# Diffusion-transformer layer with differential attention, latent attention and gated feed-forward

A Trainium2 kernel in Tile, and a series of changes to it. Each change is traced through the code, then its result is given.

The startup loads x as eight blocks of 128 rows, sums their squares on ACT and DVE, and forms column sums on PE against `ones` to get `rstd`. In parallel, the conditioning vector is contracted with `w_first`, two weight tiles per block, and `ada_columns` writes the resulting shift and scale into `modA`. `scale` and `shift_low` then write the normalised input as a high and a low part, `hH` and `hL`, which `group` multiplies into seven PSUM banks for the low-rank projections. Later phases run both attentions from an operation list ordered by `schedule`, then the feed-forward layer, with intermediate results spilled to DRAM. Inside `tc.manual_schedule` the named engines keep the code's order, and generated semaphores and slot releases order everything between engines and DMAs.

## The inputs

The reference program's inputs, by name, type and shape:

~~~text
x: float32 [1, 1024, 1024]
c: float32 [1, 1024]
ctx: float32 [1, 256, 1024]
c_ctx: float32 [1024]
w_ada: float32 [1, 1024, 6144]
b_ada: float32 [1, 6144]
w_in: float32 [1, 1024, 1952]
q_a_norm: float32 [1, 256]
kv_a_norm: float32 [1, 128]
w_q_up: float32 [1, 256, 768]
w_kv_up: float32 [1, 128, 1024]
diff_lambda: float32 [1, 4, 64]
diff_subln: float32 [1, 128]
w_out: float32 [1, 1024, 1024]
w_ffn_in: float32 [1, 1024, 5632]
w_ffn_out: float32 [1, 2816, 1024]
final_norm: float32 [1024]
~~~

## The kernel

This version passes the check below. Parts that the changes do not touch are left out, as marked.

~~~python
from contextlib import ExitStack
import numpy as np
import concourse.bass as bass
import concourse.tile as tile
from concourse import mybir
from concourse.masks import make_identity
from concourse._compat import with_exitstack
F32 = mybir.dt.float32
F32R = mybir.dt.float32r
AF = mybir.ActivationFunctionType
ALU = mybir.AluOpType
AX = mybir.AxisListType
PSUM = bass.MemoryType.PSUM
DRAM = bass.MemoryType.DRAM
P = 128
D = 1024
KD = D // P
NL = 1024
NC = 256
NT = NL + NC
HA = 4
HB = 8
QRANK = 256
KVRANK = 128
HID = 2816
FIRST = 2
SUM_MOD = (7, 0, 1), (7, 1, 0)
NJ = HID // P
GRID_W = 64
UPS = 4, 2
ENGINES = {mybir.EngineType.PE, mybir.EngineType.Activation, mybir.EngineType.DVE, mybir.EngineType.Pool}
EPS = 1e-6
LAM_INIT = 0.2
SCALE_A = 64 ** -0.5
SCALE_B = 96 ** -0.5
SLICES = ((0, 512), (512, 512), (1024, 256))
class Op:
    def __init__(self, engine, time, deps, prio, name, args):
        self.engine, self.time, self.prio, self.name, self.args = engine, time, prio, name, args
        self.deps = [d for d in deps if d is not None]
def schedule(ops, near=0.0):
# ... lines 42 to 46 left out
    def put(o):
        at = max((d.end + (0.06 if d.engine == o.engine else 0.22) for d in o.deps), default=0.0)
        ready.setdefault(o.engine, []).append((at, o))
# ... lines 50 to 52 left out
    while True:
        best = None
        for engine, waiting in ready.items():
            if waiting:
                f = free.get(engine, 0.0)
                soon = max(f, min(at for at, _ in waiting)) + near
                at, o = min((w for w in waiting if w[0] <= soon), key=lambda w: (w[1].prio, w[1].index))
                if best is None or max(f, at) < best[0]:
                    best = max(f, at), at, o
# ... lines 62 to 71 left out
PRIO = {'up': 9.7602, 'mod': -16.2433, 'sum_mod': -28.9039, 'TA': 4.3985, 'TB': 8.0341, 'lagA': 0.7749, 'lagB': 0.8936, 'near': 0.1269, 'Alatent0': -30.3466, 'Acontext': -13.9011, 'Alatent1': 7.0835, 'Amax_latent0': -5.541, 'Amax_context': -35.7654, 'Amax_latent1': -2.7267, 'Aexp0': -17.7871, 'Aexp1': 10.5797, 'Atranspose': 2.8018, 'Ahigh': -1.3379, 'Alow': 60.6189, 'Asum': 9.2393, 'Blatent0': 4.1956, 'Bcontext': 6.5453, 'Blatent1': 8.176, 'Bmax_latent0': 2.8184, 'Bmax_context': -35.8831, 'Bmax_latent1': 7.658, 'Bexp0': 32.9397, 'Bexp1': 14.8502, 'Btranspose': -4.6752, 'Bhigh': -25.4229, 'Blow': -2.2578, 'Bsum': 5.8057, 'factor': -30.7948, 'weigh': -14.4586, 'combine': -16.1753, 'inverse': 0.7428, 'normalise': -15.6487, 'square': -9.3928, 'diagonal': -2.1563, 'load': 0, 'out': 48.8141}
def attention_graph(prio=PRIO):
    ops = []
    base = [0.0]
    def op(engine, time, deps, name, *args, kind=None, late=0.0):
        o = Op(engine, time, deps, base[0] + late + prio[kind or name], name, args)
        ops.append(o)
        return o
    slots, order = {}, {}
    def slot(tag, bufs):
        got = slots.setdefault(tag, [])
        return got[-bufs] if len(got) >= bufs else None
# ... lines 84 to 86 left out
    T = []
# ... lines 88 to 152 left out
    def cat(n, deps, to):
        h = op("ACT", 0.62, deps, "cat_high", *n, kind="Bhigh", late=5.0)
        to.extend([h, op("DVE", 0.9, [h], "cat_low", *n, kind="Blow", late=5.0)])
# ... lines 156 to 162 left out
    def spread(h, qh, root):
        s = after("T", op("PE", 0.86, [root] + T[-2], "spread", h, qh, kind="diagonal"))
        a = op("DVE", 0.66, [s], "apply", h, qh, kind="diagonal")
        T.append([a])
        spreads.append(s)
# ... lines 168 to 180 left out
    def sum_mod(v):
        s = after("T", op("PE", 1.75, [mods[v]] + T[-2], "sum_mod", v, kind="sum_mod"))
        T.append([op("DVE", 0.1, [s], "keep_mod", v, kind="sum_mod")])
# ... lines 184 to 198 left out
    for i, (u, qh, j) in enumerate(units):
        A = u < HA
# ... lines 201 to 260 left out
def tile_hybrid_diffattn_mla_dit_layer(
    ctx: ExitStack,
    tc: tile.TileContext,
    xT: bass.AP,
# ... lines 265 to 278 left out
):
    nc = tc.nc
    ACT, DVE, POOL, PE = nc.scalar, nc.vector, nc.gpsimd, nc.tensor
    dma = nc.sync.dma_start
    def pool(stack, name, side=None, space=None, bufs=1):
        kw = {}
        if side:
            kw["side"] = side
        if space is not None:
            kw["space"] = space
        if space is not DRAM:
            kw["reuse_waits"] = "tile"
        return stack.enter_context(tc.tile_pool(name=name, bufs=bufs, **kw))
    def f32(ap):
        return ap.bitcast(F32)
    def split(hi, lo, src, scale=None, act_hi=True, lo_eng=None):
        if scale is None:
            if act_hi:
                ACT.activation(hi, src, AF.Copy)
            else:
                DVE.tensor_copy(hi, src)
            (lo_eng or DVE).tensor_tensor(lo, src, f32(hi), ALU.subtract)
        else:
            ACT.activation(hi, src, AF.Copy, scale=scale)
            DVE.scalar_tensor_tensor(lo, src, scale, f32(hi), ALU.mult, ALU.subtract)
    const = pool(ctx, "const")
    pe = ExitStack()
    early = pool(pe, "early", side="right")
    ring = pool(ctx, "ring")
    dram = pool(ctx, "dram", space=DRAM)
    ident = const.tile([P, P], F32, name="ident")
    make_identity(nc, ident)
    ones = const.tile([P, P], F32, name="ones")
    POOL.memset(ones, 1.0)
    eps = const.tile([P, 1], F32, name="eps")
    POOL.memset(eps, EPS)
    modA = early.tile([P, 16, 2], F32, name="modA")
    modF = const.tile([P, 32], F32, name="modF")
    scF = const.tile([P, 8], F32, name="scF")
    bT = early.tile([P, 48], F32, name="bT")
    qgain = const.tile([P, 2], F32, name="qgain")
    kvgain = const.tile([P, 1], F32, name="kvgain")
    subln = const.tile([P, 1], F32, name="subln")
    fnorm = const.tile([P, 8], F32, name="fnorm")
    nlam = const.tile([P, 1], F32, name="nlam")
    l1st = early.tile([P, HA * 8], F32, name="l1st")
    cT = early.tile([P, 16], F32, name="cT")
    QA = [dram.tile([2, P, NL], F32, name=f"QA{h}") for h in range(HA)]
    KA = [dram.tile([2, P, NT], F32, name=f"KA{h}") for h in range(HA)]
    VA = [dram.tile([10, P, 256], F32, name=f"VA{h}") for h in range(HA)]
    QB = [dram.tile([2, P, NL], F32, name=f"QB{h}") for h in range(HB // 2)]
    QRD = dram.tile([2, HB * 32, NL], F32, name="QRD")
    KB = [dram.tile([2, P, NT], F32, name=f"KB{h}") for h in range(HB // 2)]
    KRD = dram.tile([2, 32, NT], F32, name="KRD")
    LOW = dram.tile([2, 2, P, NL], F32, name="LOW")
    VB = dram.tile([10, P, HB * 128], F32, name="VB")
    nlD = dram.tile([D, NL], F32, name="nlD")
    hidD = dram.tile([NJ, P, NL], F32, name="hidD")
    def fetch_w(src, width, kk=8):
        wf = ring.tile([P, 8, P], F32, tag="wf", name="wf", bufs=2)
        wh = ring.tile([P, 8, P], F32R, tag="wh", name="wh", bufs=3)
        wl = ring.tile([P, 8, P], F32R, tag="wl", name="wl", bufs=3)
        wf, wh, wl = (t[:, :kk, :width] for t in (wf, wh, wl))
        dma(wf, src)
        return wh, wl, wf
    def load_w(src, width, kk=8):
        wh, wl, wf = fetch_w(src, width, kk)
        split(wh, wl, wf)
        return wh, wl
    def mm3(ps, wh, wl, xh, xl, kk, start=True, stop=True):
        n = 3 * kk
        i = 0
        for k in range(kk):
            for a, b in ((wh, xh), (wh, xl), (wl, xh)):
                PE.matmul(ps, a(k), b(k), start=start and i == 0, stop=stop and i == n - 1)
                i += 1
    def column_sums(ps, sq, n, first=True, last=True):
        for t in range(n // P):
            PE.matmul(ps[:, 2 * t:2 * t + 2], sq[:, t * P:(t + 1) * P], ones[:, 0:2], start=first, stop=last)
    def inverse_rms(rs, ps, count):
        ACT.activation(rs, ps.rearrange("p (t j) -> p t j", j=2)[:, :, 0], AF.Sqrt, bias=eps, scale=1.0 / count)
        DVE.reciprocal(rs, rs)
    def spread(ps, rs, n):
        for t in range(n // P):
            PE.matmul(ps[:, t * P:(t + 1) * P], rs[:, t:t + 1].to_broadcast([P, P]), ident, start=True, stop=True)
    def win_cols(c0, m):
        return w_in[:, c0 * KD:(c0 + m) * KD].rearrange("p (k c) -> p k c", k=KD)
    p1 = ExitStack()
    p2 = ExitStack()
    hpool = pool(p1, "hpool", side="right")
    hH = hpool.tile([P, KD, NT], F32R, name="hH")
    hL = hpool.tile([P, KD, NT], F32R, name="hL")
    mmp = pool(p2, "mm", space=PSUM)
    def mm_tile():
        return mmp.tile([P, 512], F32, tag="mm", name="mm", bufs=8)
    def h_parts(t0, n):
        return lambda k: hH[:, k, t0:t0 + n], lambda k: hL[:, k, t0:t0 + n]
    st = ExitStack()
    sp = pool(st, "startup")
    ct = sp.tile([16, P], F32, name="ct")
    dma(ct, cc.rearrange("(c p) -> c p", p=P))
    x = sp.tile([P, KD, NT], F32, name="x")
    def part_tile(tag):
        return sp.tile([P, KD, P], F32R, tag=tag, name=tag, bufs=4)
    def room(tag, n):
        return f32(part_tile(tag)).rearrange("p a b -> p (a b)")[:, 0:n]
    pieces = slice(0, 512), slice(512, NT)
    acc = [room("wal", 512), room("wal", 768)]
    sqs = [room("wah", 512), room("wah", 768)]
    small = room("wal", 512)
    smalls = small[0:60, 384:512]
    lp = small[:, 0:256].rearrange("p (a b) -> p a b", b=64)
    pr = small[:, 256:384].rearrange("p (a b) -> p a b", b=64)
    def load_x(k):
        dma(x[:, k, :], xT[k * P:(k + 1) * P, :])
    def load_ada(k):
        was = []
        for i in range(2):
            was.append(sp.tile([P, KD, P], F32, tag="wa", name="wa", bufs=3))
            dma(was[i].rearrange("p r c -> p (r c)"), w_first[k][:, i * D:(i + 1) * D])
        return was
    def split_ada(wa, between=None):
        wah, wal = ([part_tile(tag) for i in range(2)] for tag in ("wah", "wal"))
        for i in range(2):
            ACT.activation(wah[i], wa[i], AF.Copy)
        for i in range(2):
            DVE.tensor_tensor(wal[i], wa[i], f32(wah[i]), ALU.subtract)
            if i == 0 and between:
                between()
        return wah, wal
    def mix_cols(i):
        return win_cols(1536 + (256, 0, 128)[i], P)
    st.enter_context(tc.manual_schedule(engines=ENGINES))
    load_x(0)
    load_x(1)
    was = [load_ada(0)]
    dma(smalls, vecs.rearrange("(c p) -> c p", p=P))
    dma(lp, diff_lambda.rearrange("a b -> (a b)").partition_broadcast(P))
    mixw = []
    for k in range(2, KD, 2):
        load_x(k)
        load_x(k + 1)
        if k < KD - 2:
            mixw.append(fetch_w(mix_cols(k // 2 - 1), P))
    was.append(load_ada(1))
    wkr = sp.tile([P, KD, 32], F32, name="wkr")
    ACT.activation(ct, ct, AF.Silu)
    ctp = mm_tile()
    PE.transpose(ctp[:, 0:16], ct, ident[0:16, 0:16])
    DVE.tensor_copy(cT, ctp[:, 0:16])
    c4 = sp.tile([P, KD, 4], F32R, name="c4")
    cv = cT.rearrange("p (j r) -> p r j", j=2)
    split(c4[:, :, 0:2], c4[:, :, 2:4], cv, act_hi=False)
    sel = sp.tile([4, 2], F32, name="sel")
    for i in range(2):
        DVE.tensor_tensor(sel[:, i:i + 1], ident[0:4, i:i + 1], ident[0:4, i + 2:i + 3], ALU.add)
    def ada_whole(k):
        for i in range(2):
            for r in range(KD):
                PE.matmul(adp[0:2, i * P:(i + 1) * P], cv[:, r, :], was[k][i][:, r, :], start=r == 0, stop=r == KD - 1)
    def ada_parts(w):
        for i in range(2):
            for n, p in enumerate(w):
                for r in range(KD):
                    PE.matmul(adp[0:4, i * P:(i + 1) * P], c4[:, r, :], p[i][:, r, :], start=r + n == 0, stop=r == KD - 1 and n == 1)
    def ada_row(m):
        row = sp.tile([4, 256], F32, tag="row", name="row", bufs=1)[0:m]
        ACT.activation(row, adp[0:m, 0:256], AF.Copy)
        return row, sel if m == 4 else ident[0:2, 0:2]
    def ada_turn(row, sel):
        for i in range(2):
            PE.matmul(adp[:, 256 + 2 * i:258 + 2 * i], row[:, i * P:(i + 1) * P], sel, start=True, stop=True)
    def ada_columns(k):
        for i in range(2):
            DVE.tensor_scalar(modA[:, 8 * i + k, :], adp[:, 256 + 2 * i:258 + 2 * i], bT[:, 8 * i + k:8 * i + k + 1],
                              float(i), ALU.add, ALU.add)
    def scale(k):
        for j, (t0, n) in ((0, (0, 512)), (0, (512, 512)), (1, (1024, 256))):
            sl = slice(t0, t0 + n)
            sh, sc, t = modA[:, k, j:j + 1], modA[:, 8 + k, j:j + 1], x[:, k, sl]
            DVE.scalar_tensor_tensor(t, t, sc, rstd[:, sl], ALU.mult, ALU.mult)
            ACT.activation(hH[:, k, sl], t, AF.Identity, bias=sh)
    def shift_low(k):
        for j, (t0, n) in ((0, (0, 1024)), (1, (1024, 256))):
            sl = slice(t0, t0 + n)
            DVE.scalar_tensor_tensor(hL[:, k, sl], x[:, k, sl], modA[:, k, j:j + 1], f32(hH[:, k, sl]),
                                     ALU.add, ALU.subtract)
    warm = mm_tile()
    adp = mm_tile()
    for k in range(KD):
        for sq, to, sl in zip(sqs, acc, pieces):
            sq = sq if k else to
            ACT.activation(sq, x[:, k, sl], AF.Square)
            if k:
                DVE.tensor_tensor(to, to, sq, ALU.add)
        if k == 2:
            btp = mm_tile()
# ... lines 476 to 482 left out
            s2 = const.tile([P, 2], F32, name="s2")
            DVE.tensor_reduce(s2, pr, AX.X, ALU.add)
            ACT.activation(nlam, eps, AF.Sqrt)
        if k == 3:
            ada_whole(0)
        if k == 6:
            row = ada_row(2)
        if k in (5, 6):
            split(*mixw[k - 5])
        if k >= KD - 3:
            for t0 in (0, 512):
                PE.matmul(warm, ones, x[:, k, t0:t0 + 512], start=True, stop=True)
    ada_turn(*row)
    rstd = sp.tile([P, NT], F32, name="rstd")
    rsc = sp.tile([P, 10], F32, name="rsc")
    msp = mm_tile()
    column_sums(msp, acc[0], 512)
    column_sums(msp[:, 8:], acc[1], 768)
    inverse_rms(rsc, msp[:, 0:20], D)
    ada_columns(0)
    for i, (t0, n) in enumerate(SLICES):
        rb = mm_tile()
        spread(rb, rsc[:, t0 // P:], n)
        ACT.activation(rstd[:, t0:t0 + n], rb[:, :n], AF.Copy)
    low = [(0, i) for i in range(3)] + [(1, i) for i in range(2)] + [(2, i) for i in range(2)]
    lows = [mm_tile() for _ in low]
    scale(0)
    mixw.append(fetch_w(mix_cols(2), P))
    was.append(load_ada(2))
    dma(wkr, win_cols(1920, 32))
    ada_whole(1)
    row = ada_row(2)
    shift_low(0)
    split(*mixw[2])
    wads = {}
    wk2 = const.tile([P, KD, 64], F32R, name="wk2")
    def group(k, part, which=low):
        for ps, (b, i) in zip(lows[low.index(which[0]):], which):
            t0, n = SLICES[i]
            x_ = h_parts(t0, n)[part]
            for w in range(2 - part):
                PE.matmul(ps[:, :n], mixw[b][w][:, k, :], x_(k), start=k == 0 and part == 0 and w == 0,
                          stop=k == KD - 1 and part == 1)
    group(0, 0, low[:5])
    ada_turn(*row)
    for k in range(KD):
        if k + 3 < KD:
            was.append(load_ada(k + 3))
        if k + 1 < KD:
            ada_columns(k + 1)
            scale(k + 1)
        low_part = (lambda: shift_low(k + 1)) if k + 1 < KD else None
        if k + 3 < KD:
            wads[k + 3] = split_ada(was[k + 3], low_part)
        elif low_part:
            low_part()
        if k == 4:
            split(wk2[:, :, 0:32], wk2[:, :, 32:64], wkr)
        if k:
            group(k, 0)
        else:
            group(0, 1, low[:5])
            group(0, 0, low[5:])
        if k + 2 < KD:
            if k:
                ada_parts(wads[k + 2])
            else:
                ada_whole(2)
            row = ada_row(4 if k else 2)
        group(k, 1, low if k else low[5:])
        if k + 2 < KD:
            ada_turn(*row)
    st.close()
    p2.enter_context(tc.manual_schedule(engines={mybir.EngineType.PE}))
    stg = pool(p2, "stg", side="right")
    def stage(name, dt=F32, bufs=2):
        return stg.tile([P, 512], dt, tag=name, name=name, bufs=bufs)
    def proj(wh, wl, m, t0, n):
        ps = mm_tile()[:m, :n]
        mm3(ps, lambda k: wh[:, k, :], lambda k: wl[:, k, :], *h_parts(t0, n), KD)
        return ps
    cos = stg.tile([P, NL], F32, tag="cos", name="cosB", bufs=1)
    sin = stg.tile([P, NL], F32, tag="sin", name="sinB", bufs=1)
    dma(cos, ropeB[0])
    dma(sin, ropeB[1])
    def rope(ps, m, t0, n, cos, sin, mask):
# ... lines 569 to 574 left out
        return t1
    def spill(src, m, n, dst_hi, dst_lo, scale=None):
        h, l = stage("sth", F32R)[:m, :n], stage("stl", F32R)[:m, :n]
        split(h, l, src, scale)
        dma(dst_hi, f32(h))
        dma(dst_lo, f32(l))
    SHUF_A = [(i + 16) % 32 for i in range(32)]
    SHUF_B = [(i // 16) * 16 + (i + 8) % 16 for i in range(32)]
# ... lines 583 to 592 left out
    def mod_row(piece, k):
        wa = stage("wa2", bufs=3)
        dma(wa, w_ada[k * P:(k + 1) * P, piece * 512:piece * 512 + 512])
        if k == 0:
            maccs[piece] = stage("macc")
        to = wa if k else maccs[piece]
        POOL.tensor_scalar(to, wa, cT[:, k:k + 1], 1.0, ALU.mult, ALU.mult)
        if k:
            POOL.tensor_tensor(maccs[piece], maccs[piece], wa, ALU.add)
    def mod_sum(piece):
        ps = mm_tile()
        column_sums(ps, maccs[piece], 512)
        DVE.tensor_tensor(modF[:, piece * 4:piece * 4 + 4],
                          ps[:, 0:8].rearrange("p (c j) -> p c j", j=2)[:, :, 0],
                          bT[:, 16 + piece * 4:20 + piece * 4], ALU.add)
    def mod_step(n):
        for _ in range(min(n, len(rows_left))):
# ... lines 610 to 613 left out
            if k == KD - 1:
                sums_left.append(piece)
    stB = ExitStack()
    bp = pool(stB, "bpool")
    wqH = bp.tile([P, 2, 384], F32R, name="wqH")
    wqL = bp.tile([P, 2, 384], F32R, name="wqL")
    wkH = bp.tile([P, 1024], F32R, name="wkH")
    wkL = bp.tile([P, 1024], F32R, name="wkL")
    raws, sqs = {}, {}
    for j, (ps, (b, i)) in enumerate(zip(lows, low)):
        n = SLICES[i][1]
        raws[b, i] = bp.tile([P, n], F32, name=f"raw{b}{i}")
        tag = ("nh0", "nl0", "nh1", "nl1", "nh2", "nl2")[j] if j < 6 else None
        sqs[b, i] = (bp.tile([P, 512], F32, tag=tag, name="sq", bufs=1) if tag else stage("sh"))[:, :n]
        ACT.activation(raws[b, i], ps[:, :n], AF.Copy)
        ACT.activation(sqs[b, i], ps[:, :n], AF.Square)
    rsq = const.tile([P, 8], F32, name="rsq")
    rskv = const.tile([P, 10], F32, name="rskv")
    def low_stats():
        ps = mm_tile()
        for i in range(3):
            column_sums(ps[:, i * 8:], sqs[0, i], SLICES[i][1])
        for i in range(2):
            for t in range(4):
                for b in (1, 2):
                    PE.matmul(ps[:, 20 + i * 8 + 2 * t:22 + i * 8 + 2 * t], sqs[b, i][:, t * P:(t + 1) * P],
                              ones[:, 0:2], start=b == 1, stop=b == 2)
        inverse_rms(rskv, ps[:, 0:20], KVRANK)
        inverse_rms(rsq, ps[:, 20:36], QRANK)
    def up_weights():
        for k in range(2):
            wf = ring.tile([P, 8, P], F32, tag="wf", name="wf", bufs=2).rearrange("p a b -> p (a b)")[:, 0:384]
            dma(wf[:, 0:P], w_q_up[k * P:(k + 1) * P, 0:P])
            dma(wf[:, P:3 * P], w_q_up[k * P:(k + 1) * P, 512:768])
            split(wqH[:, k, :], wqL[:, k, :], wf)
        wf = ring.tile([P, 8, P], F32, tag="wf", name="wf", bufs=2).rearrange("p a b -> p (a b)")
        dma(wf, w_kv_up)
        split(wkH, wkL, wf)
    def low_norm(i, bs, gain, box):
        def run():
            t0, n = SLICES[i]
            ps = mm_tile()
            spread(ps, (rsq if bs[0] else rskv)[:, t0 // P:], n)
            for b in bs:
                r = raws[b, i]
                DVE.scalar_tensor_tensor(r, r, gain[:, b - bs[0]:b - bs[0] + 1], ps[:, :n], ALU.mult, ALU.mult)
                h = bp.tile([P, 512], F32R, tag=f"nh{b}", name="nh", bufs=1)[:, :n]
                l = bp.tile([P, 512], F32R, tag=f"nl{b}", name="nl", bufs=1)[:, :n]
                split(h, l, r)
                if b:
                    dma(LOW[b - 1, 0, :, t0:t0 + n], f32(h))
# ... lines 665 to 667 left out
    def up_tasks(i):
        t0, n = SLICES[i]
        tsl = slice(t0, t0 + n)
        cn, kn = [], []
        got = [low_norm(i, (0,), kvgain, kn)]
        def qn(b):
            ps = mm_tile()
            mm3(ps, lambda k: wqH[:, k, b * P:(b + 1) * P], lambda k: wqL[:, k, b * P:(b + 1) * P],
                lambda k: cn[k][0], lambda k: cn[k][1], 2)
            if b == 0:
                spill(ps, P, n, QB[0][0, :, tsl], QB[0][1, :, tsl])
# ... lines 679 to 681 left out
        def kn_(b):
            ps = mm_tile()[:, :n]
            mm3(ps, lambda k: wkH[:, b * P:(b + 1) * P], lambda k: wkL[:, b * P:(b + 1) * P],
                lambda k: kn[0][0], lambda k: kn[0][1], 1)
            spill(ps, P, n, KB[b][0, :, tsl], KB[b][1, :, tsl])
        def vn(t):
            ps = mm_tile()
            tt = slice(t * P, (t + 1) * P)
            mm3(ps, lambda k: kn[0][0][:, tt], lambda k: kn[0][1][:, tt],
                lambda k: wkH[:, 512:1024], lambda k: wkL[:, 512:1024], 1)
            vst = stg.tile([P, 1024], F32R, tag="vst", name="vst", bufs=3)
            v4 = vst.rearrange("p (h b c) -> p h b c", b=4, c=64)
            p4 = ps.rearrange("p (h b c) -> p h b c", b=2, c=64)
            ACT.activation(v4[:, :, 0::3, :], p4, AF.Copy)
            DVE.tensor_tensor(v4[:, :, 1:3, :], p4, f32(v4[:, :, 0::3, :]), ALU.subtract)
            dma(VB[t0 // P + t], f32(vst))
# ... lines 698 to 710 left out
    def next_weights():
        if bases:
            ahead.append(load_w(win_cols(bases.pop(0), P), P))
# ... lines 714 to 731 left out
    def v_out(h, t0, n, v):
# ... lines 733 to 735 left out
        vst = stg.tile([P, 1024], F32R, tag="vst", name="vst", bufs=3)
# ... lines 737 to 759 left out
    def load_kv(u, n):
        p = at0 if n % 2 else at
        kt = p.tile([P, 2, NT], F32R, tag="kt", name="kt", bufs=1)
        vt = p.tile([P, 10, 256], F32R, tag="vt", name="vt", bufs=1)
# ... lines 764 to 771 left out
    def load_q(u, qh, n):
        qt = (at0 if n % 2 else at).tile([P, 2, 2, 512], F32R, tag="qt", name="qt", bufs=1)
# ... lines 774 to 779 left out
    def load_rope(u, qh, j):
        qr = at0.tile([P, 512], F32R, tag="qr", name="qr", bufs=2)
# ... lines 782 to 785 left out
    cos = stg.tile([P, NL], F32, tag="cos", name="cosA", bufs=1)
    sin = stg.tile([P, NL], F32, tag="sin", name="sinA", bufs=1)
# ... lines 788 to 791 left out
    for which, dst in ((0, KA), (1, QA)):
        for h in range(HA):
# ... lines 794 to 811 left out
            if h == 1:
# ... lines 813 to 816 left out
                else:
                    kv[HA] = load_kv(HA, 1)
                    KR = at0.tile([P, NT], F32R, name="KRt")
# ... lines 820 to 826 left out
    for k in range(2):
        wf, wh, wl = (ring.tile([P, 8, P], dt, tag=t, name=t, bufs=m).rearrange("p a b -> p (a b)")[:, :512]
# ... lines 829 to 841 left out
    S = lps.tile([P, 2 * NT], F32, name="S")
# ... lines 843 to 848 left out
    SEG = (((1024, 1024, 256), (0, 0, 512), (512, 512, 512)),
           ((1280, 0, 256), (1536, 256, 512), (2048, 768, 512)))
    BANKS = ({0, 1}, {3, 4})
    class Attention:
        def __init__(self):
# ... lines 854 to 857 left out
            self.ms = at.tile([P, HA * 8], F32, name="ms")
            room = [ring.tile([P, 8, P], F32R, tag=t, name="stage", bufs=3) for t in ("wh", "wl")]
            room += [ring.tile([P, 8, P], F32, tag="wf", name="stage", bufs=2).bitcast(F32R) for i in range(2)]
            self.stage = [t.rearrange("p a b -> p (a b)") for t in room]
            self.cn, self.o = {}, {}
        def stats(self, n):
            if n not in self.s:
                self.s[n] = [at.tile([P, 2], F32, tag=tag, name=tag, bufs=6) for tag in ("nm", "nmc", "ls")]
            return self.s[n]
        def load_kv(self, u, n):
            if n > 1:
                self.kv[u] = load_kv(u, n)
        def load_q(self, u, qh, n):
            if n > 1:
                self.qd[u, qh] = load_q(u, qh, n)
        def load_rope(self, u, qh, j):
            if (u, qh, j) not in self.qr:
                self.qr[u, qh, j] = load_rope(u, qh, j)
        def load_low(self, i):
            for k in range(2):
                for s in range(2):
                    t = self.cn[i, k, s] = lat.tile([P, 512], F32R, name=f"cn{i}{k}{s}")
                    dma(f32(t), LOW[k, s, :, i * 512:i * 512 + 512])
        def up(self, i, b):
            self.T["u", i, b] = lps.tile([P, 512], F32, tag="T", name="T", bufs=2)
            mm3(self.T["u", i, b], *(lambda k, s=s: ups[k][s][:, b * P:(b + 1) * P] for s in range(2)),
                *(lambda k, s=s: self.cn[i, k, s] for s in range(2)), 2)
        def staged(self, i, b, s):
            return self.stage[(i * 3 + b) % 4][:, s * 512:s * 512 + 512]
        def up_high(self, i, b):
            ACT.activation(self.staged(i, b, 0), self.T["u", i, b], AF.Copy)
        def up_low(self, i, b):
            DVE.tensor_tensor(self.staged(i, b, 1), self.T["u", i, b], f32(self.staged(i, b, 0)), ALU.subtract)
        def up_out(self, i, b):
            for s in range(2):
                dma(QB[b][s, :, i * 512:i * 512 + 512], f32(self.staged(i, b, s)))
# ... lines 894 to 912 left out
        def context(self, n):
            for i in range(2):
                self.scores(n, i, (0,), {2})
        def latent(self, n, i):
            self.scores(n, i, (1, 2), BANKS[i])
        def max_context(self, n):
            sl = S[:, NL:NL + 512].rearrange("p (j c) -> p j c", j=2)
            on_banks(DVE.tensor_reduce(self.stats(n)[1], sl, AX.X, ALU.max, negate=True), {2}, DVE)
        def max_latent(self, n, i):
            sl = S[:, i * (NT + 256):i * (NT + 256) + NL]
            on_banks(DVE.tensor_reduce(self.stats(n)[0][:, i:i + 1], sl, AX.X, ALU.max, negate=True), BANKS[i], DVE)
        def least(self, n, i):
            nm, nmc = self.s[n][0][:, i:i + 1], self.s[n][1][:, i:i + 1]
            DVE.tensor_scalar(nm, nm, nmc, None, ALU.min)
        def exp(self, n, i):
            u, qh, b, j = n
            if u < HA and i:
                e = self.epool.tile([P, NT], F32, tag="e2", name="e2", bufs=3)
            elif u < HA and b == 0:
                e = self.epool.tile([P, NT], F32, tag="e1", name="e1", bufs=3)
            else:
                e = at.tile([P, NT], F32, tag="e", name="e", bufs=8)
# ... lines 935 to 945 left out
        def weigh(self, n):
            POOL.tensor_scalar(self.e[n, 1], self.e[n, 1], self.s[n][2][:, 1:2], 1.0, ALU.mult, ALU.mult)
        def combine(self, n):
            POOL.tensor_tensor(self.e[n, 0], self.e[n, 0], self.e[n, 1], ALU.add)
        def inverse(self, n, i):
            DVE.reciprocal(self.s[n][2][:, i:i + 1], self.s[n][2][:, i:i + 1])
        def normalise(self, n, i):
            POOL.tensor_scalar(self.e[n, i], self.e[n, i], self.s[n][2][:, i:i + 1], 1.0, ALU.mult, ALU.mult)
        def transpose(self, c):
            u, qh, j, kc = c
            self.T[c] = lps.tile([P, 512], F32, tag="T", name="T", bufs=2)
# ... lines 957 to 959 left out
        def high(self, c):
            self.ph[c] = at.tile([P, 512], F32R, tag="ph", name="ph", bufs=3)
            ACT.activation(self.ph[c], self.T[c], AF.Copy)
        def low(self, c):
            self.pl[c] = at.tile([P, 512], F32R, tag="pl", name="pl", bufs=3)
            DVE.tensor_tensor(self.pl[c], self.T[c], f32(self.ph[c]), ALU.subtract)
        def sum_high(self, c):
            u, qh, j, kc = c
            if kc == 0:
                self.acc[u, qh, j] = lps.tile([P, 512], F32, tag="acc", name="acc", bufs=1)
# ... lines 970 to 973 left out
        def sum_low(self, c):
            u, qh, j, kc = c
            v = slice(j * P, (j + 1) * P) if u >= HA else slice(0, P)
            PE.matmul(self.acc[u, qh, j], self.kv[u][1][:, kc, v], self.pl[c], start=False, stop=kc == 9)
        def evac_a(self, u, qh):
            ACT.activation(oT[:, u, qh * 512:qh * 512 + 512], self.acc[u, qh, 0], AF.Copy)
        def halves(self, u, j):
            return slice(64 * j, 64 * j + 64), slice(64 - 64 * j, 128 - 64 * j)
        def evac_b(self, u, qh, j):
            mine, other = self.halves(u, j)
            if j == 0:
                self.o[u, qh] = at.tile([P, 512], F32, tag="otmp", name="otmp", bufs=2)
            ACT.activation(self.o[u, qh][mine, :], self.acc[u, qh, j][other, :], AF.Copy)
        def add_b(self, u, qh, j):
            o = self.o[u, qh][self.halves(u, j)[0], :]
            DVE.tensor_tensor(o, self.acc[u, qh, j][self.halves(u, j)[0], :], o, ALU.add)
        def cat(self, u, qh, j, s):
            return catB[0][self.halves(u, j)[0], u - HA, s, qh * 512:qh * 512 + 512]
        def cat_high(self, u, qh, j):
            ACT.activation(self.cat(u, qh, j, 0), self.o[u, qh][self.halves(u, j)[0], :], AF.Copy)
        def cat_low(self, u, qh, j):
            DVE.tensor_tensor(self.cat(u, qh, j, 1), self.o[u, qh][self.halves(u, j)[0], :],
                              f32(self.cat(u, qh, j, 0)), ALU.subtract)
        def square(self, h, qh):
            o = oT[:, h, qh * 512:qh * 512 + 512]
            self.sq = at.tile([P, 512], F32, tag="sq", name="sq", bufs=1)
            POOL.tensor_tensor(self.sq, o, o, ALU.mult)
        def sums(self, h, qh):
            self.T["s"] = lps.tile([P, 512], F32, tag="T", name="T", bufs=2)
            column_sums(self.T["s"], self.sq, 512)
        def keep_sums(self, h, qh):
            DVE.tensor_copy(self.ms[:, h * 8 + qh * 4:h * 8 + qh * 4 + 4],
                            self.T["s"][:, 0:8].rearrange("p (t j) -> p t j", j=2)[:, :, 0])
        def mean(self):
            DVE.scalar_tensor_tensor(l1st, l1st, EPS * P, l1st, ALU.mult, ALU.mult)
            DVE.tensor_tensor(self.ms, self.ms, l1st, ALU.add)
        def root(self):
            ACT.activation(self.ms, self.ms, AF.Sqrt, scale=1.0 / P)
        def inverse_root(self):
            DVE.reciprocal(self.ms, self.ms)
        def spread(self, h, qh):
            self.T["s"] = lps.tile([P, 512], F32, tag="T", name="T", bufs=2)
            spread(self.T["s"], self.ms[:, h * 8 + qh * 4:h * 8 + qh * 4 + 4], 512)
        def apply(self, h, qh):
            o = oT[:, h, qh * 512:qh * 512 + 512]
            DVE.scalar_tensor_tensor(o, o, subln, self.T["s"], ALU.mult, ALU.mult)
        def load_mod(self, v, k):
            self.wm[v, k] = ring.tile([P, 8, P], F32, tag="wf", name="wm", bufs=2).rearrange("p a b -> p (a b)")
            dma(self.wm[v, k], w_ada[k * P:(k + 1) * P, v * D:(v + 1) * D])
        def weigh_mod(self, v, k, half):
            sl = slice(half * 512, half * 512 + 512)
            if v not in self.mod:
                tag = ("wh", "wl")[v % 2]
                self.mod[v] = f32(ring.tile([P, 8, P], F32R, tag=tag, name="mod", bufs=3)).rearrange("p a b -> p (a b)")
            to = self.wm[v, k] if k else self.mod[v]
            POOL.tensor_scalar(to[:, sl], self.wm[v, k][:, sl], cT[:, k:k + 1], 1.0, ALU.mult, ALU.mult)
        def add_mod(self, v, k, half):
            sl = slice(half * 512, half * 512 + 512)
            POOL.tensor_tensor(self.mod[v][:, sl], self.mod[v][:, sl], self.wm[v, k][:, sl], ALU.add)
        def sum_mod(self, v):
            self.T["m"] = lps.tile([P, 512], F32, tag="T", name="T", bufs=2)
            column_sums(self.T["m"], self.mod[v], D)
        def keep_mod(self, v):
            DVE.tensor_tensor(modF[:, 8 * v:8 * v + 8], self.T["m"][:, 0:16].rearrange("p (t j) -> p t j", j=2)[:, :, 0],
                              bT[:, 16 + 8 * v:24 + 8 * v], ALU.add)
        def fetch_out(self, d):
            self.wo[d] = fetch_w(w_out[d], P)
        def high_out(self, d):
            ACT.activation(self.wo[d][0], self.wo[d][2], AF.Copy)
        def low_out(self, d):
            DVE.tensor_tensor(self.wo[d][1], self.wo[d][2], f32(self.wo[d][0]), ALU.subtract)
# ... lines 1045 to 1050 left out
    def load_out(d):
        return load_w(w_out[d], P)
# ... lines 1053 to 1058 left out
    with tc.manual_schedule(engines=ENGINES):
        le = lps.tile([P, 512], F32, tag="acc", name="acc", bufs=1)[:, 0:2]
# ... lines 1061 to 1064 left out
        for i, o in enumerate(ops):
            if oT is None and o.name == "evac_a":
                pU.close()
                oT = pool(p3, "catp", side="right").tile([P, HA, NL], F32, name="oT")
            getattr(em, o.name)(*o.args)
            if i == last_a:
                em.p3e.close()
                catB.append(pool(p3, "catb", side="right").tile([P, 4, 2, NL], F32R, name="catB"))
# ... lines 1073 to 1078 left out
    def block():
        return keep.tile([P, 512], F32R, tag="block", name="block", bufs=32)
    nl = {(d, qh): f32(block()) for qh in range(2) for d in (range(KD) if qh == 0 else (4, 5, 6, 7, 0, 1, 2, 3))}
    def tmp_tile(tag, bufs=2):
        return tmp.tile([P, 512], F32, tag=tag, name=tag, bufs=bufs)
# ... lines 1084 to 1096 left out
    def stat(t0, n):
# ... lines 1098 to 1103 left out
        rs = tmp.tile([P, 4], F32, tag="rs", name="rs", bufs=2)[:, :n // P]
        inverse_rms(rs, ps[:, 0:2 * (n // P)], D)
        return rs
    def spread_stat(rs, n):
        rb = mm_tile()[:, :n]
        spread(rb, rs, n)
        return rb
    parts = {}
    def split_block(name, src):
        parts[name] = block(), block()
        split(*parts[name], src)
    def scale2(k, qh, rb):
        DVE.scalar_tensor_tensor(nl[k, qh], nl[k, qh], scF[:, k:k + 1], rb, ALU.mult, ALU.mult)
    def shift2(k, qh):
        ACT.activation(nl[k, qh], nl[k, qh], AF.Identity, bias=modF[:, 8 + k:9 + k])
# ... lines 1119 to 1126 left out
    catA = [op.tile([P, HA, 2, 512], F32R, name=f"catA{i}") for i in range(2)]
# ... lines 1128 to 1137 left out
    def residual(qh, d, ps, banks=None):
        sl = slice(qh * 512, qh * 512 + 512)
        xr = op.tile([P, 512], F32, tag="xr", name="xr", bufs=3)
# ... lines 1141 to 1147 left out
    def place(i):
        if i % 5 < 3:
            tag = ("T", "T", "acc")[i % 5]
            return lps.tile([P, 512], F32, tag=tag, name="ps", bufs=2 if tag == "T" else 1), None
# ... lines 1152 to 1165 left out
    def mm_tile():
        return mmp.tile([P, 512], F32, tag="mm", name="mm", bufs=8)
# ... lines 1168 to 1176 left out
    def fresh():
        return keep2.tile([P, 512], F32R, tag="fresh", name="fresh", bufs=24)
    def block():
        kept[0] += 1
        return fresh() if kept[0] <= 24 else keep.tile([P, 512], F32R, tag="block", name="block", bufs=32)
# ... lines 1182 to 1191 left out
    class Hidden:
        def __init__(self, j, now=True):
            self.j = j
            self.g, self.u = (ring.tile([P, 8, P], F32, tag="wf", name="wf", bufs=2) for _ in range(2))
            dma(self.g, w_ffn_in[j, 0])
            dma(self.u, w_ffn_in[j, 1])
            if now:
                for step in (self.first, self.sums, self.odd, self.even, self.last):
                    step()
        def first(self, halves=False):
            a = self.pair(ring, "wh", "wl", 3)
            if halves:
# ... lines 1204 to 1208 left out
        def sums(self, room=None):
            self.st1, self.st2 = s1, s2 = room or [ff.tile([P, 8, P], F32, tag=t, name=t, bufs=1) for t in ("s1", "s2")]
# ... lines 1211 to 1215 left out
        def odd(self, eng=None):
            a = self.pair(ff, "sh", "sl", 2)
            split(*a, self.st1, lo_eng=eng)
            self.s1, self.s3 = self.both(a)
# ... lines 1220 to 1223 left out
        def last(self, eng=None):
            self.a22 = [ff.tile([P, 4, P], F32R, tag=t, name=t, bufs=2) for t in ("uh", "ul")]
            split(*self.a22, self.u[:, 4:8], lo_eng=eng)
        def pair(self, pool, hi, lo, bufs):
            return [pool.tile([P, 8, P], F32R, tag=t, name=t, bufs=bufs) for t in (hi, lo)]
        def both(self, a):
            return [t[:, 0:4] for t in a], [t[:, 4:8] for t in a]
        def tile(self, tag, bufs=2):
            return ff.tile([P, 512], F32, tag=tag, name=tag, bufs=bufs)
        def p1(self, after=True):
            self.a = mm_tile()
            product(self.a, self.a11, (1, 1))
            if after:
                self.copy1()
        def copy1(self):
            self.v = tmp_tile("acc")
            ACT.activation(self.v, self.a, AF.Copy)
        def p2(self, after=True):
            self.b = mm_tile()
            product(self.b, self.a12, (2, 1))
# ... lines 1244 to 1249 left out
        def p5(self):
            c = mm_tile()
            product(c, self.s1, ("T1",))
            self.v5 = self.tile("v5")
# ... lines 1254 to 1258 left out
        def p4(self):
            self.e = mm_tile()
            product(self.e, self.a22, ("T4",))
# ... lines 1262 to 1268 left out
        def p7(self):
# ... lines 1270 to 1273 left out
            for i, (eng, other, op, gate) in enumerate(((DVE, self.e, ALU.subtract, self.sg0), (POOL, self.v5, ALU.add, self.sg1))):
                hd = self.tile("hd", 3)
# ... lines 1276 to 1278 left out
                if i and self.j < NJ // 2:
                    hd = self.tile("hd", 3)
# ... lines 1281 to 1283 left out
    with tc.manual_schedule(engines=ENGINES):
# ... lines 1285 to 1312 left out
        def part(name, src):
            def high(k):
                parts[(*name, k)] = block(), block()
                ACT.activation(parts[(*name, k)][0], src(k), AF.Copy)
            def low(k):
                h, l = parts[(*name, k)]
                DVE.tensor_tensor(l, src(k), f32(h), minus)
# ... lines 1320 to 1354 left out
    NH = NJ // 2
    pairs = [(c, min(2, NH - c)) for c in range(0, NH, 2)]
    raws = [0]
    RAW = "wf", "wf", "wh", "wl", "wh", "wl", "wh", "wl"
    def raw(src, n, tag=None):
        tag = tag or RAW[raws[0] % 8]
        raws[0] += 1
        if tag == "raw":
            r = fo.tile([P, 8, P], F32, tag=tag, name=tag, bufs=2)
        else:
            r = ring.tile([P, 8, P], F32 if tag == "wf" else F32R, tag=tag, name=tag, bufs=2 if tag == "wf" else 3)
# ... lines 1366 to 1368 left out
    def weights(a, b, s, tag=None):
        c, n = pairs[s]
        return raw(w_ffn_out[b * NH + c:b * NH + c + n, :, a * 512:a * 512 + 512].rearrange("c p t -> p c t"), n, tag)
    def hidden_src(a, b, s):
        c, n = pairs[s]
        return hidD[a * NH + c:a * NH + c + n, :, b * 512:b * 512 + 512].rearrange("c p t -> p c t")
    def hidden(a, b, s, tag=None):
        return raw(hidden_src(a, b, s), pairs[s][1], tag)
    X, Y = {}, {}
    def sum_tile(name, n, dt=F32):
        tag = f"{name}{n}"
        return fo2.tile([P, n, 512], dt, tag=tag, name=tag, bufs=NH // 2 if n == 2 else 1)
    def left(name, s):
# ... lines 1382 to 1394 left out
        return r
    def right(name, s):
        n = pairs[s][1]
        last = name == "p4" and ("wf", "raw")[s % 2]
# ... lines 1399 to 1412 left out
    def prepare(name, s):
        c, n = pairs[s]
        a, b = left(name, s), right(name, s)
        if name == "p4":
            hi = sum_tile("Y", n, F32R)
            tag = RAW[2 + s % 2]
            lo = ring.tile([P, 8, P], F32R, tag=tag, name=tag, bufs=3).rearrange("p a b -> p (a b)")
            lo = lo.rearrange("p (c t) -> p c t", c=2)
        for i in range(n):
# ... lines 1422 to 1425 left out
            ready[name, c + i] = wh, wl, xh, xl
    def chunk_product(name, c, ps, ds, t0=0, first=True):
        wh, wl, xh, xl = ready[name, c]
        for d in ds:
# ... lines 1430 to 1435 left out
    def load_res(i, b):
        r = fo.tile([P, 2, 512], F32, tag="res", name="res", bufs=8)
# ... lines 1438 to 1441 left out
    def add_to(d, b, src, t0=0):
        dst = res[d, b][:, t0:t0 + src.shape[-1]]
        DVE.scalar_tensor_tensor(dst, src, modF[:, 24 + d:25 + d], dst, ALU.mult, ALU.add)
        return dst
# ... lines 1446 to 1460 left out
    def prescale(d, t0):
        y = res[d, 0][:, t0:t0 + 256]
        POOL.tensor_scalar(y, y, fnorm[:, d:d + 1], 1.0, ALU.mult, ALU.mult)
# ... lines 1464 to 1478 left out
    AHEAD = 3
# ... lines 1480 to 1493 left out
    def mm_tile():
        taken[0] += 1
        return spare[(taken[0] - 1) % len(spare)]
    FIRST_IN = "p1", "p5", "p2"
# ... lines 1498 to 1508 left out
    AT = 2, 6, 5, 10
    SHARED = 4, 2
# ... lines 1511 to 1525 left out
    ACT.activation(tmp.tile([P, 1], F32, name="root"), eps, AF.Sqrt)
# ... lines 1527 to 1544 left out
def _rope_tables(dim, reps):
# ... lines 1546 to 1554 left out
    return np.stack([np.tile(cos, (reps, 1)), np.tile(sin, (reps, 1))])
def kernel(**inputs):
# ... lines 1557 to 1559 left out
    def by_chunk(w):
        return w.reshape(KD, P, -1).transpose(1, 0, 2).reshape(P, -1)
# ... lines 1562 to 1582 left out
    for name, v in lay:
        v = np.ascontiguousarray(v)
        arrays[f"in_{name}_dram"] = v
        args.append(nc.dram_tensor(f"in_{name}_dram", v.shape, mybir.dt.from_np(v.dtype), kind="ExternalInput").ap())
    args.append(nc.dram_tensor("out_0_dram", (D, NL), F32, kind="ExternalOutput").ap())
# ... lines 1588 to 1592 left out
~~~

## The check

Each version is built for the chip and then run in the instruction-level simulator with its race detector on. The run must end, and the outputs must be finite and agree with the reference within bounds. A version can fail by a data race (a PSUM bank conflict among them), a semaphore race, a deadlock, NaN or inf, wrong values, a read of memory that it has not written, or a refusal by the build. The simulator fills memory that was never written with NaN and refuses most reads of bytes that still belong to an earlier tile. Tile gives a tile its slot at its first write; tiles of one tag take their slots in the order in which the code first writes them, while other ready work may be reordered; a deadlock over slots is found when the kernel is built.

## Change 1, to the kernel above

~~~diff
--- before.py
+++ after.py
@@ -415,12 +415,13 @@
     dma(smalls, vecs.rearrange("(c p) -> c p", p=P))
     dma(lp, diff_lambda.rearrange("a b -> (a b)").partition_broadcast(P))
     mixw = []
-    for k in range(2, KD, 2):
+    for k in range(2, KD):
         load_x(k)
-        load_x(k + 1)
-        if k < KD - 2:
-            mixw.append(fetch_w(mix_cols(k // 2 - 1), P))
+        if k == 5:
+            mixw.append(fetch_w(mix_cols(0), P))
     was.append(load_ada(1))
+    mixw.append(fetch_w(mix_cols(1), P))
+    was.append(load_ada(2))
     wkr = sp.tile([P, KD, 32], F32, name="wkr")
     ACT.activation(ct, ct, AF.Silu)
     ctp = mm_tile()
~~~

The change reorders the startup loads, fetching mixw[0] after x block 5 and mixw[1] after load_ada(1), and adds a load_ada(2) there while the later was.append(load_ada(2)) stays. Two things are to be checked: whether was[k] holds block k of w_first wherever ada_whole and split_ada index it, and whether each wa tile gets one of the three slots without waiting on work queued behind it.

`was` starts as `[load_ada(0)]`, and the changed lines append blocks 1 and 2, so `ada_whole(0)` to `ada_whole(2)` read the right blocks. The retained `was.append(load_ada(2))` makes was[3] a second copy of block 2. At k=0 the loop appends `load_ada(3)` as was[4], while `split_ada(was[k + 3], low_part)` reads was[3]. From there was[n] holds block n-1: wads[3] to wads[7] come from blocks 2 to 6, and block 7, in was[8], is never read.

Tag `wa` has three slots and each load writes two tiles, so a tile waits for the third one before it. The second tile of `load_ada(1)` waits for `ada_whole(0)`, the second of was[2] for `ada_whole(1)`, and the second of was[3] for `ada_whole(2)`. Those matmuls need only weights fetched ahead of the waiting tile, mixw[2] included, and later tiles wait at most for `ada_whole(2)` or for splits of tiles loaded before them, so every slot comes free.

`ada_parts(wads[k + 2])` therefore feeds `ada_columns(3)` to `ada_columns(7)` with the preceding block's sums. Shift and scale are wrong on 640 of the 1024 rows.

Verdict: it gives wrong values.

Result: the version gave wrong values.

~~~text
output 0 (1, 1024, 1024): relative error 1.003e+00 (under 2e-2 is asked for); farthest at (0, 230, 928): -4.501870155334473 for 7.556991100311279
~~~

## Change 2, to the kernel above

~~~diff
--- before.py
+++ after.py
@@ -365,9 +365,6 @@
         return w_in[:, c0 * KD:(c0 + m) * KD].rearrange("p (k c) -> p k c", k=KD)
     p1 = ExitStack()
     p2 = ExitStack()
-    hpool = pool(p1, "hpool", side="right")
-    hH = hpool.tile([P, KD, NT], F32R, name="hH")
-    hL = hpool.tile([P, KD, NT], F32R, name="hL")
     mmp = pool(p2, "mm", space=PSUM)
     def mm_tile():
         return mmp.tile([P, 512], F32, tag="mm", name="mm", bufs=8)
@@ -375,6 +372,8 @@
         return lambda k: hH[:, k, t0:t0 + n], lambda k: hL[:, k, t0:t0 + n]
     st = ExitStack()
     sp = pool(st, "startup")
+    p0 = ExitStack()
+    first = pool(p0, "first", side="right")
     ct = sp.tile([16, P], F32, name="ct")
     dma(ct, cc.rearrange("(c p) -> c p", p=P))
     x = sp.tile([P, KD, NT], F32, name="x")
@@ -394,7 +393,8 @@
     def load_ada(k):
         was = []
         for i in range(2):
-            was.append(sp.tile([P, KD, P], F32, tag="wa", name="wa", bufs=3))
+            was.append(first.tile([P, KD, P], F32, name=f"wa{k}{i}") if k < 1 else
+                       sp.tile([P, KD, P], F32, tag="wa", name="wa", bufs=3))
             dma(was[i].rearrange("p r c -> p (r c)"), w_first[k][:, i * D:(i + 1) * D])
         return was
     def split_ada(wa, between=None):
@@ -415,12 +415,13 @@
     dma(smalls, vecs.rearrange("(c p) -> c p", p=P))
     dma(lp, diff_lambda.rearrange("a b -> (a b)").partition_broadcast(P))
     mixw = []
-    for k in range(2, KD, 2):
+    for k in range(2, KD):
         load_x(k)
-        load_x(k + 1)
-        if k < KD - 2:
-            mixw.append(fetch_w(mix_cols(k // 2 - 1), P))
+        if k == 5:
+            mixw.append(fetch_w(mix_cols(0), P))
     was.append(load_ada(1))
+    mixw.append(fetch_w(mix_cols(1), P))
+    was.append(load_ada(2))
     wkr = sp.tile([P, KD, 32], F32, name="wkr")
     ACT.activation(ct, ct, AF.Silu)
     ctp = mm_tile()
@@ -465,11 +466,12 @@
                                      ALU.add, ALU.subtract)
     warm = mm_tile()
     adp = mm_tile()
+    msp = [mm_tile() for _ in range(2)]
     for k in range(KD):
         for sq, to, sl in zip(sqs, acc, pieces):
             sq = sq if k else to
             ACT.activation(sq, x[:, k, sl], AF.Square)
-            if k:
+            if 0 < k < KD - 1:
                 DVE.tensor_tensor(to, to, sq, ALU.add)
         if k == 2:
             btp = mm_tile()
@@ -485,35 +487,42 @@
             ACT.activation(nlam, eps, AF.Sqrt)
         if k == 3:
             ada_whole(0)
+        if k == 5:
+            row = ada_row(2)
         if k == 6:
-            row = ada_row(2)
+            split(*mixw[0])
+            ada_turn(*row)
+            ada_columns(0)
         if k in (5, 6):
-            split(*mixw[k - 5])
-        if k >= KD - 3:
             for t0 in (0, 512):
                 PE.matmul(warm, ones, x[:, k, t0:t0 + 512], start=True, stop=True)
-    ada_turn(*row)
     rstd = sp.tile([P, NT], F32, name="rstd")
     rsc = sp.tile([P, 10], F32, name="rsc")
-    msp = mm_tile()
-    column_sums(msp, acc[0], 512)
-    column_sums(msp[:, 8:], acc[1], 768)
-    inverse_rms(rsc, msp[:, 0:20], D)
-    ada_columns(0)
-    for i, (t0, n) in enumerate(SLICES):
+    def sums_of(i, sq, first):
+        for t in range(6 if i else 4):
+            PE.matmul(msp[i][:, 2 * t:2 * t + 2], sq[:, t * P:(t + 1) * P], ones[:, 0:2], start=first and t == 0,
+                      stop=not first and t == (5 if i else 3))
+    for first_, parts_ in ((True, acc), (False, sqs)):
+        for i in range(2):
+            sums_of(i, parts_[i], first_)
+    for i in range(2):
+        inverse_rms(rsc[:, 4 * i:10 if i else 4], msp[i][:, 0:12 if i else 8], D)
+    for t0, n in SLICES:
         rb = mm_tile()
         spread(rb, rsc[:, t0 // P:], n)
         ACT.activation(rstd[:, t0:t0 + n], rb[:, :n], AF.Copy)
+    p0.close()
+    hpool = pool(p1, "hpool", side="right")
+    hL = hpool.tile([P, KD, NT], F32R, name="hL")
+    hH = hpool.tile([P, KD, NT], F32R, name="hH")
     low = [(0, i) for i in range(3)] + [(1, i) for i in range(2)] + [(2, i) for i in range(2)]
     lows = [mm_tile() for _ in low]
     scale(0)
+    ada_whole(1)
+    ACT.activation(mixw[1][0], mixw[1][2], AF.Copy)
+    row = ada_row(2)
+    dma(wkr, win_cols(1920, 32))
     mixw.append(fetch_w(mix_cols(2), P))
-    was.append(load_ada(2))
-    dma(wkr, win_cols(1920, 32))
-    ada_whole(1)
-    row = ada_row(2)
-    shift_low(0)
-    split(*mixw[2])
     wads = {}
     wk2 = const.tile([P, KD, 64], F32R, name="wk2")
     def group(k, part, which=low):
@@ -523,9 +532,25 @@
             for w in range(2 - part):
                 PE.matmul(ps[:, :n], mixw[b][w][:, k, :], x_(k), start=k == 0 and part == 0 and w == 0,
                           stop=k == KD - 1 and part == 1)
-    group(0, 0, low[:5])
+    kv_, q0, q1 = low[:3], low[3:5], low[5:]
+    group(0, 0, kv_)
     ada_turn(*row)
-    for k in range(KD):
+    shift_low(0)
+    DVE.tensor_tensor(mixw[1][1], mixw[1][2], f32(mixw[1][0]), ALU.subtract)
+    group(0, 1, kv_)
+    ada_columns(1)
+    scale(1)
+    group(0, 0, q0)
+    group(0, 1, q0)
+    split(*mixw[2])
+    was.append(load_ada(3))
+    ada_whole(2)
+    row = ada_row(2)
+    wads[3] = split_ada(was[3], lambda: shift_low(1))
+    group(0, 0, q1)
+    group(0, 1, q1)
+    ada_turn(*row)
+    for k in range(1, KD):
         if k + 3 < KD:
             was.append(load_ada(k + 3))
         if k + 1 < KD:
@@ -538,18 +563,11 @@
             low_part()
         if k == 4:
             split(wk2[:, :, 0:32], wk2[:, :, 32:64], wkr)
-        if k:
-            group(k, 0)
-        else:
-            group(0, 1, low[:5])
-            group(0, 0, low[5:])
+        group(k, 0)
         if k + 2 < KD:
-            if k:
-                ada_parts(wads[k + 2])
-            else:
-                ada_whole(2)
-            row = ada_row(4 if k else 2)
-        group(k, 1, low if k else low[5:])
+            ada_parts(wads[k + 2])
+            row = ada_row(4)
+        group(k, 1)
         if k + 2 < KD:
             ada_turn(*row)
     st.close()
~~~

The change puts load_ada(0) in a pool named first, opens hpool after closing it, sums the last squares on PE into two msp tiles, and reorders the startup. Two things are to be checked: whether every msp column adds its acc and sqs products once under the new start flags, and whether the last read of wa00 and wa01 precedes the writes of hL and hH to those bytes.

`msp[0]` and `msp[1]` are separate [P, 512] F32 tiles, one 2 KiB bank each. In each, only t=0 of the `acc` pass has `start`. The Trainium skill's PSUM page says such a matmul clears the written bits of its whole bank over the quadrants it writes, here all four. The later column pairs of `acc` find clear bits and overwrite; the `sqs` pass finds set bits and adds. With `0 < k < KD - 1`, `acc` holds blocks 0 to 6 and `sqs` keeps block 7. Columns 0:8 and 0:12 thus receive each block once, and rsc gets 4 and 6 values.

`wa00` and `wa01` are read only by `ada_whole(0)`, at k=3. `ada_row(2)` reads the `adp` it wrote, `ada_turn` reads that row, and `ada_columns(0)` turns the result into `modA`. `scale(0)`, the first writer of `hH`, reads that `modA`. `shift_low(0)`, the first writer of `hL`, reads `hH`. Each link is a data dependence, so both tiles of `first` are finished with before `hpool` is written.

Verdict: it passes the check.

Result: the version passed the check.

## Change 3, on top of change 2

~~~diff
--- before.py
+++ after.py
@@ -393,7 +393,7 @@
     def load_ada(k):
         was = []
         for i in range(2):
-            was.append(first.tile([P, KD, P], F32, name=f"wa{k}{i}") if k < 1 else
+            was.append(first.tile([P, KD, P], F32, name=f"wa{k}{i}") if k < 3 else
                        sp.tile([P, KD, P], F32, tag="wa", name="wa", bufs=3))
             dma(was[i].rearrange("p r c -> p (r c)"), w_first[k][:, i * D:(i + 1) * D])
         return was
@@ -511,15 +511,16 @@
         rb = mm_tile()
         spread(rb, rsc[:, t0 // P:], n)
         ACT.activation(rstd[:, t0:t0 + n], rb[:, :n], AF.Copy)
+    ada_whole(1)
+    row = ada_row(2)
     p0.close()
     hpool = pool(p1, "hpool", side="right")
+    hH = hpool.tile([P, KD, NT], F32R, name="hH")
     hL = hpool.tile([P, KD, NT], F32R, name="hL")
-    hH = hpool.tile([P, KD, NT], F32R, name="hH")
     low = [(0, i) for i in range(3)] + [(1, i) for i in range(2)] + [(2, i) for i in range(2)]
     lows = [mm_tile() for _ in low]
     scale(0)
     ada_whole(1)
-    ACT.activation(mixw[1][0], mixw[1][2], AF.Copy)
     row = ada_row(2)
     dma(wkr, win_cols(1920, 32))
     mixw.append(fetch_w(mix_cols(2), P))
@@ -536,7 +537,7 @@
     group(0, 0, kv_)
     ada_turn(*row)
     shift_low(0)
-    DVE.tensor_tensor(mixw[1][1], mixw[1][2], f32(mixw[1][0]), ALU.subtract)
+    split(*mixw[1])
     group(0, 1, kv_)
     ada_columns(1)
     scale(1)
~~~

The change puts the tiles of load_ada(0) to load_ada(2) in first, adds ada_whole(1) and ada_row(2) before p0.close(), swaps hH and hL, and splits mixw[1] later in one call. Two things are to be checked: whether every read of was[1] and was[2] precedes the handover of first's bytes to hpool, and whether the second ada_row(2) can take the single row slot.

`first` now holds six 4 KiB tiles, 24 KiB per partition. `hpool` opens on the same side where `first` stood, and its 80 KiB cover those bytes. A tile is released only after all its accessors, and a tile takes its whole slot at its first write. The second `ada_whole(1)` still comes before any `group` on PE, but `ada_whole(2)`, reading `wa20` and `wa21`, comes after `group(0, 0, kv_)`, which reads `hH`, and `group(0, 1, kv_)`, which reads `hL`.

That closes a circle: the covering `hpool` tile waits for `ada_whole(2)`, PE holds `ada_whole(2)` behind both groups, and the groups wait for `hH` and `hL`. `shift_low(0)`, which reads one and writes the other, never runs. Behind it on DVE stand the low half of `split(*mixw[1])` and `scale(1)`; behind `scale(1)` on ACT stands `split_ada(was[3], ...)`. The three `wa` slots stay with both tiles of was[3] and the first of was[4], and the second waits. The two `wf` slots stay with mixw[1] and mixw[2].

The first `row` of `ada_whole(1)` has no reader, so its single slot frees after the copy. The build deadlocks.

Verdict: it deadlocks.

Result: the version deadlocked.

~~~text
DeadlockException: Deadlock detected!
Tile wa_419 (needed by I-420, InstDMACopy from kernel.py::398) is waiting for a slot of tag 'wa' (without tag= or offset=, a tile's tag is its name) of pool 'startup' (bufs=3); all of that tag's slots are held by wa_377, wa_379, wa_417.
Tile wf_902 (needed by I-905, InstDMACopy from kernel.py::342) is waiting for a slot of tag 'wf' (without tag= or offset=, a tile's tag is its name) of pool 'ring' (bufs=2); all of that tag's slots are held by wf_153, wf_341.
If the tiles on a line above must be live at the same time, raise bufs= for their tag or give some of them another tag.
  line 1607, in kernel: with tile.TileContext(nc) as tc:
~~~

## Change 4, on top of change 2

~~~diff
--- before.py
+++ after.py
@@ -487,27 +487,22 @@
             ACT.activation(nlam, eps, AF.Sqrt)
         if k == 3:
             ada_whole(0)
-        if k == 5:
+        if k == 6:
             row = ada_row(2)
-        if k == 6:
-            split(*mixw[0])
-            ada_turn(*row)
-            ada_columns(0)
         if k in (5, 6):
+            split(*mixw[k - 5])
+        if k >= KD - 3:
             for t0 in (0, 512):
                 PE.matmul(warm, ones, x[:, k, t0:t0 + 512], start=True, stop=True)
+    ada_turn(*row)
     rstd = sp.tile([P, NT], F32, name="rstd")
     rsc = sp.tile([P, 10], F32, name="rsc")
-    def sums_of(i, sq, first):
-        for t in range(6 if i else 4):
-            PE.matmul(msp[i][:, 2 * t:2 * t + 2], sq[:, t * P:(t + 1) * P], ones[:, 0:2], start=first and t == 0,
-                      stop=not first and t == (5 if i else 3))
-    for first_, parts_ in ((True, acc), (False, sqs)):
-        for i in range(2):
-            sums_of(i, parts_[i], first_)
-    for i in range(2):
-        inverse_rms(rsc[:, 4 * i:10 if i else 4], msp[i][:, 0:12 if i else 8], D)
-    for t0, n in SLICES:
+    msp = mm_tile()
+    column_sums(msp, acc[0], 512)
+    column_sums(msp[:, 8:], acc[1], 768)
+    inverse_rms(rsc, msp[:, 0:20], D)
+    ada_columns(0)
+    for i, (t0, n) in enumerate(SLICES):
         rb = mm_tile()
         spread(rb, rsc[:, t0 // P:], n)
         ACT.activation(rstd[:, t0:t0 + n], rb[:, :n], AF.Copy)
~~~

The change restores the single msp tile fed by column_sums from acc, with the earlier places for ada_turn, ada_columns(0) and the mixw splits, and leaves the squares loop as it is. Two things are to be checked: whether acc contains the squares of all KD blocks of x when column_sums reads it, and whether mixw[1][2] still holds its weights when mixw[1] is split again.

The squares loop adds only under `if 0 < k < KD - 1`. At k=0 ACT writes the squares straight into `acc`, and k=1 to 6 add `sqs` to it. At k=7 ACT writes `sqs` and no add follows. The restored `column_sums(msp, acc[0], 512)` and `column_sums(msp[:, 8:], acc[1], 768)` read only `acc`, and the pass over `sqs` is gone. The sum covers 896 of 1024 rows, while `inverse_rms(rsc, msp[:, 0:20], D)` still divides by 1024.

mixw[1] is now split at k=6, and the retained `ACT.activation(mixw[1][0], mixw[1][2], AF.Copy)` and later DVE subtract write it again. Those reads keep its `wf` tile live; mixw[2] takes the other of the two slots, freed by the split of mixw[0]. The rewrite produces the same values, before `group(0, 0, q0)`, the first matmuls to read it. That place is harmless.

With block 7 (rows 896 to 1023) missing, `rstd` is too large in every column, by a factor of sqrt(8/7), about 7 percent, where blocks have equal energy. `scale` multiplies every block by it, so the layer's values are wrong.

Verdict: it gives wrong values.

Result: the version gave wrong values.

~~~text
output 0 (1, 1024, 1024): relative error 1.752e-01 (under 2e-2 is asked for); farthest at (0, 33, 262): -1.1495380401611328 for 4.417840480804443
~~~

## Change 5, on top of change 2

~~~diff
--- before.py
+++ after.py
@@ -393,7 +393,7 @@
     def load_ada(k):
         was = []
         for i in range(2):
-            was.append(first.tile([P, KD, P], F32, name=f"wa{k}{i}") if k < 1 else
+            was.append(first.tile([P, KD, P], F32, name=f"wa{k}{i}") if k < 3 else
                        sp.tile([P, KD, P], F32, tag="wa", name="wa", bufs=3))
             dma(was[i].rearrange("p r c -> p (r c)"), w_first[k][:, i * D:(i + 1) * D])
         return was
@@ -518,9 +518,6 @@
     low = [(0, i) for i in range(3)] + [(1, i) for i in range(2)] + [(2, i) for i in range(2)]
     lows = [mm_tile() for _ in low]
     scale(0)
-    ada_whole(1)
-    ACT.activation(mixw[1][0], mixw[1][2], AF.Copy)
-    row = ada_row(2)
     dma(wkr, win_cols(1920, 32))
     mixw.append(fetch_w(mix_cols(2), P))
     wads = {}
@@ -536,7 +533,7 @@
     group(0, 0, kv_)
     ada_turn(*row)
     shift_low(0)
-    DVE.tensor_tensor(mixw[1][1], mixw[1][2], f32(mixw[1][0]), ALU.subtract)
+    split(*mixw[1])
     group(0, 1, kv_)
     ada_columns(1)
     scale(1)
~~~

The change puts the tiles of load_ada(0) to load_ada(2) in first, removes ada_whole(1) and its ada_row(2) after scale(0), and splits mixw[1] in one call after shift_low(0). Two things are to be checked: whether row holds block 1's sums at the ada_turn before ada_columns(1), and whether ada_whole(2) reads was[2] while those bytes still belong to first.

With `ada_whole(1)` and its `ada_row(2)` gone, the last assignment to `row` before `ada_columns(1)` is the one at k=5, after `ada_whole(0)`. `ada_turn(*row)` would put block 0's sums into block 1's shift and scale, which is a wrong-value fault. It would show only in a run, and the build comes first.

was[2] lies in `wa20` and `wa21` of `first`, whose 24 KiB are covered by the 80 KiB of `hpool`, opened in its place. Their release waits for `ada_whole(2)`. On PE that stands behind `group(0, 0, kv_)`, which reads `hH`, and `group(0, 1, kv_)`, which reads `hL`. The covering tile cannot take its slot before that release, so `shift_low(0)`, which reads `hH` and writes `hL`, never runs, and the groups never finish.

Behind it on DVE, `split(*mixw[1])` cannot finish and `scale(1)` cannot start; ACT therefore never reaches `split_ada(was[3], ...)`. The `wa` slots, three in all, are held by was[3]'s two tiles and was[4]'s first, so was[4]'s second waits. Both `wf` slots stay with mixw[1] and mixw[2]. The build deadlocks.

Verdict: it deadlocks.

Result: the version deadlocked.

~~~text
DeadlockException: Deadlock detected!
Tile wa_383 (needed by I-384, InstDMACopy from kernel.py::398) is waiting for a slot of tag 'wa' (without tag= or offset=, a tile's tag is its name) of pool 'startup' (bufs=3); all of that tag's slots are held by wa_341, wa_343, wa_381.
Tile wf_866 (needed by I-869, InstDMACopy from kernel.py::342) is waiting for a slot of tag 'wf' (without tag= or offset=, a tile's tag is its name) of pool 'ring' (bufs=2); all of that tag's slots are held by wf_153, wf_305.
If the tiles on a line above must be live at the same time, raise bufs= for their tag or give some of them another tag.
  line 1603, in kernel: with tile.TileContext(nc) as tc:
~~~
